# A change to a kernel

A Trainium2 kernel in Tile for eight cores. Each change is traced through the code before it is run; then its result is given, and at the end why.

## The inputs

From the reference program:

~~~python
D_MODEL = 1024
BATCH = 1
SEQ = 1024
DEPTH = 2
N_A_LAYERS = DEPTH // 2
N_B_LAYERS = DEPTH - N_A_LAYERS
CONV_WIDTH = 31
N_HEADS = 8
HEAD_DIM = D_MODEL // N_HEADS // 2
V_DIM = 2 * HEAD_DIM
QK_WIDTH = N_HEADS * 2 * HEAD_DIM
V_WIDTH = N_HEADS * V_DIM
D_FF = -(-(8 * D_MODEL) // (3 * 256)) * 256
Q_BLOCK = 128
EPS = 1e-6
kernel_name = "yoco_conformer_diffattn_alibi"
_drawn_inputs = setup_float32
def setup_float32(seed: int = 0) -> dict:
    key = jax.random.key(0)
    ks = iter(jax.random.split(key, 32))
    f32 = jnp.float32
    def nrm(shape, scale):
        return jax.random.normal(next(ks), shape, f32) * scale
    def gain(shape):
        return 1.0 + nrm(shape, 0.02)
    D = D_MODEL
    return {
        "x": nrm((BATCH, SEQ, D), 1.0),
        "conv_norm_g": gain((N_A_LAYERS, D)),
        "pw1_w": nrm((N_A_LAYERS, D, 2 * D), D ** -0.5),
        "pw1_b": nrm((N_A_LAYERS, 2 * D), 0.02),
        "dw_w": nrm((N_A_LAYERS, CONV_WIDTH, D), CONV_WIDTH ** -0.5),
        "dw_b": nrm((N_A_LAYERS, D), 0.02),
        "conv_ln_g": gain((N_A_LAYERS, D)),
        "conv_ln_b": nrm((N_A_LAYERS, D), 0.02),
        "pw2_w": nrm((N_A_LAYERS, D, D), D ** -0.5),
        "pw2_b": nrm((N_A_LAYERS, D), 0.02),
        "kv_norm_g": gain((D,)),
        "w_k": nrm((D, QK_WIDTH), D ** -0.5),
        "w_v": nrm((D, V_WIDTH), D ** -0.5),
        "attn_norm_g": gain((N_B_LAYERS, D)),
        "w_q": nrm((N_B_LAYERS, D, QK_WIDTH), D ** -0.5),
        "lambda_q1": nrm((N_B_LAYERS, HEAD_DIM), 0.1),
        "lambda_k1": nrm((N_B_LAYERS, HEAD_DIM), 0.1),
        "lambda_q2": nrm((N_B_LAYERS, HEAD_DIM), 0.1),
        "lambda_k2": nrm((N_B_LAYERS, HEAD_DIM), 0.1),
        "subln_g": gain((N_B_LAYERS, V_DIM)),
        "w_o": nrm((N_B_LAYERS, V_WIDTH, D), V_WIDTH ** -0.5),
        "ffn_norm_g": gain((DEPTH, D)),
        "ffn_w1": nrm((DEPTH, D, D_FF), D ** -0.5),
        "ffn_w3": nrm((DEPTH, D, D_FF), D ** -0.5),
        "ffn_w2": nrm((DEPTH, D_FF, D), D_FF ** -0.5),
        "final_norm_g": gain((D,)),
    }
def setup_float32(seed=0):
    import zlib
    import numpy as np
    out = dict(_drawn_inputs(seed))
    spreads = {}
    factors = {'conv_norm_g': 3.462,
     'pw1_b': 2.898,
     'conv_ln_g': 2.968,
     'conv_ln_b': 3.198,
     'kv_norm_g': 4.477,
     'attn_norm_g': 6.401,
     'lambda_k2': 4.003,
     'subln_g': 6.205,
     'ffn_norm_g': 2.88,
     'final_norm_g': 2.812}
    for name, (base, spread) in spreads.items():
        noise = np.random.default_rng([zlib.crc32(name.encode()), seed]).standard_normal(out[name].shape)
        drawn = base * np.exp(spread * noise) if base else spread * noise
        out[name] = __import__('jax').numpy.asarray(drawn.astype(out[name].dtype))
    for name, factor in factors.items():
        out[name] = (out[name] * factor).astype(out[name].dtype)
    return out
def setup_inputs():
    return {k: jnp.asarray(v).astype(jnp.bfloat16) for k, v in setup_float32(0).items()}
~~~

## The kernel

This version passes the check below.

~~~python
import math
from contextlib import ExitStack
import ml_dtypes
import numpy as np
from concourse import bass, mybir
from concourse.libnrt import PhysicalAddress, get_dma_mask_from_physical
from concourse.replica_groups import logical_to_physical_core_id
BF = mybir.dt.bfloat16
F32 = mybir.dt.float32
HF = mybir.dt.float16
ACT = mybir.ActivationFunctionType
ALU = mybir.AluOpType
POOL = mybir.EngineType.Pool
CHIP = [list(range(8))]
D = 1024
KB = 8
T = 128
HALO = 30
TH = T + HALO
UX = T + 28
FFH = 1408
NFB = 11
EPS = 1e-6
LAMBDA_INIT = 0.8 - 0.6 * math.exp(-0.3)
NEG = -1.0e30
def input_shard_spec():
    return {
        "ffn_w1": (None, None, "hbm"),
        "ffn_w3": (None, None, "hbm"),
        "ffn_w2": (None, "hbm", None),
    }
def _percore():
    t = np.zeros((8, 128, 12), np.float32)
    for c in range(8):
        sl = 2.0 ** (-(c + 1.0))
        t[c, :, 0] = 0.0 if c < 1 else 1.0
        t[c, :, 9] = -sl
    return t
def _dist():
    p = np.arange(128, dtype=np.float32)[:, None]
    y = np.arange(1024, dtype=np.float32)[None, :]
    d = y - 896 - p
    return np.where(d <= 0, d, NEG).astype(np.float32)
def _consts():
    c = np.zeros((128, 288), np.float32)
    c[:, 0:128] = np.eye(128)
    for j in range(4):
        c[32 * j : 32 * j + 32, 128:160] = np.eye(32)
    c[:, 160:288] = 1.0
    return c.astype(ml_dtypes.bfloat16)
def kernel(tc, ins, outs):
    nc = tc.nc
    percore = nc.inline_tensor(_percore(), name="percore_tab")
    dist_t = nc.inline_tensor(_dist(), name="dist_tab")
    const_t = nc.inline_tensor(_consts(), name="const_tab")
    with (
        tc.sbuf_pool(name="sb", bufs=1) as sb,
        tc.sbuf_pool(name="wp", bufs=18) as wp,
        tc.sbuf_pool(name="wk", bufs=2) as wk,
        tc.psum_pool(name="pbig", bufs=2) as pbig,
        tc.psum_pool(name="ptp", bufs=4) as ptp,
        ExitStack() as es,
    ):
        ctr = [0]
        def uid():
            ctr[0] += 1
            return ctr[0]
        def big():
            return pbig.tile([128, 2, 512], F32, tag="big", name=f"big{uid()}")
        def bank():
            return ptp.tile([128, 512], F32, tag="tp", name=f"b{uid()}")
        def tpt(shape, dt=HF):
            return ptp.tile(shape, dt, tag="tp", name=f"tp{uid()}")
        def small(n=1):
            return wk.tile([128, n], F32, tag=f"sm{n}", bufs=8, name=f"sm{uid()}")
        recv_x = [sb.tile([128, KB + 1, T], HF, name=f"recv_x{i}") for i in range(2)]
        recv_p = [sb.tile([128, D], HF, name=f"recv_p{i}") for i in range(2)]
        recv_q = sb.tile([128, 8, T], HF, name="recv_q")
        recv_k = sb.tile([128, 8, T], HF, name="recv_k")
        recv_v = sb.tile([128, 8, T], HF, name="recv_v")
        recv_o = sb.tile([128, 8, T], HF, name="recv_o")
        recv_out = sb.tile([128, 4, 8, 256], BF, name="recv_out")
        cc = es.enter_context(
            tc.collective(
                replica_groups=CHIP,
                shared_outs=[t[:] for t in (*recv_x, *recv_p, recv_q, recv_k, recv_v, recv_o, recv_out)],
                sems=12,
            )
        )
        sems = cc.sems
        es.enter_context(tc.manual_schedule())
        sy = nc.sync
        cb = sb.tile([128, 288], BF, name="cb")
        nc.scalar.dma_start(out=cb[:, 0:160], in_=const_t[:, 0:160])
        nc.scalar.preload_act_table(ACT.Silu)
        def wt():
            return wp.tile([128, 2048], BF, tag="w", name=f"w{uid()}")
        def wload(src, after=None):
            t = wt()
            n = src.shape[1] * src.shape[2]
            v = t[:, :n].rearrange("p (k n) -> p k n", k=src.shape[1])
            ld = sy.dma_start(out=v, in_=src)
            if after is not None:
                tc.add_manual_dep(
                    ld.ins, after.ins.name, mybir.DependencyInfo(mybir.DependencyClass.Sync, mybir.DependencyReason.DATA), reason="keep the exchange clear"
                )
            return v
        wrm = sb.tile([128, 512], BF, name="wrm")
        nc.vector.memset(wrm[:], 0.0)
        pw1 = ins["pw1_w"][0].rearrange("(k p) n -> p k n", p=128)
        w_gate0 = wt().rearrange("p (k n) -> p k n", k=KB)
        sy.dma_start(out=w_gate0[:, 0:4, :], in_=pw1[:, 0:4, 1024:1280])
        pid = sy.partition_id()
        xin = ins["x"][0].rearrange("(c p) n -> c p n", p=T)
        xb = sb.tile([128, D], BF, tag="xb", name="xb")
        xh = sb.tile([HALO, D], BF, tag="part", name="xh")
        sy.dma_start(out=xb[:], in_=xin[bass.ds(pid, 1)].rearrange("o p n -> (o p) n"))
        sy.dma_start(out=xh[:], in_=xin[bass.ds((pid + 7) % 8, 1), T - HALO :, :].rearrange("o p n -> (o p) n"))
        ident = cb[:, 0:128]
        istk = cb[:, 128:160]
        ones = cb[:, 160:288]
        dwq = sb.tile([8, 4 * D], BF, tag="shC", name="dwq")
        dwv = dwq[:].rearrange("q (g j c) -> q g j c", g=32, j=4)
        dw = ins["dw_w"][0]
        va = sb.tile([24, 128], BF, name="va")
        rows = sb.tile([1, 2048], BF, tag="shR", name="rows")
        nc.vector.memset(dwv[:, :, 3, :], 0.0)
        nc.gpsimd.dma_start(out=va[0:8, :], in_=ins["conv_norm_g"][0].rearrange("(k p) -> k p", p=128))
        nc.gpsimd.dma_start(out=va[8:24, :], in_=ins["pw1_b"][0].rearrange("(k p) -> k p", p=128))
        for j in range(4):
            n = 8 if j < 3 else 7
            nc.scalar.dma_start(out=dwv[:n, :, j, :], in_=dw[j : j + 4 * (n - 1) + 1 : 4, :].rearrange("q (g c) -> q g c", c=32))
        ident16 = sb.tile([128, 128], HF, name="ident16")
        nc.vector.tensor_copy(ident16[:], ident)
        id32 = sb.tile([128, 128], HF, name="id32")
        nc.vector.tensor_scalar(id32[:], ident, 32.0, None, op0=ALU.mult)
        ones16 = sb.tile([128, 128], HF, name="ones16")
        nc.gpsimd.memset(ones16[:], 1.0)
        hmask = sb.tile([128, TH], HF, name="hmask")
        nc.gpsimd.memset(hmask[:], 1.0)
        uh = sb.tile([128, 8, 160], HF, tag="shU", name="uh")
        nc.gpsimd.memset(uh[:, :, TH:], 0.0)
        mhalf = sb.tile([128, 1], F32, name="mhalf")
        nc.gpsimd.memset(mhalf[:], -0.5)
        vecs = sb.tile([128, 128], BF, name="vecs")
        nc.gpsimd.memset(vecs[:], 0.0)
        sy.dma_start(out=w_gate0[:, 4:8, :], in_=pw1[:, 4:8, 1024:1280])
        w_pw1 = []
        for c in range(4):
            pair = [w_gate0] if c == 0 else [wload(pw1[:, :, 1024 + 256 * c : 1280 + 256 * c])]
            w_pw1.append(pair + [wload(pw1[:, :, 256 * c : 256 * c + 256])])
            if c == 0:
                pc = sb.tile([128, 12], F32, name="pc")
                sy.dma_start(out=pc[:], in_=percore[bass.ds(pid, 1), :, :].rearrange("o p f -> (o p) f"))
        nc.gpsimd.dma_start(out=rows[:, 0:1024], in_=ins["dw_b"][0:1, :])
        nc.gpsimd.dma_start(out=cb[:, 160:], in_=const_t[:, 160:])
        vsrc = [
            (ins["conv_ln_g"][0], 8),
            (ins["conv_ln_b"][0], 8),
            (ins["ffn_norm_g"][0], 8),
            (ins["ffn_norm_g"][1], 8),
            (ins["kv_norm_g"], 8),
            (ins["attn_norm_g"][0], 8),
            (ins["subln_g"][0], 1),
        ]
        off, r0 = [], 0
        for ap, n in vsrc:
            off.append(r0)
            r0 += n
        LG, LB, FG0, FG1, KVG, AG, SG = off
        def rows_w(ap, after=None):
            return [wload(ap[:, 2 * c : min(ap.shape[1], 2 * c + 2), :], after) for c in range((ap.shape[1] + 1) // 2)]
        def cols_w(ap, lo, hi, after=None):
            return [wload(ap[:, 4 * kh : 4 * kh + 4, lo:hi], after) for kh in range(2)]
        for (ap, n), r0 in zip(vsrc, off):
            sy.dma_start(out=vecs[r0 : r0 + n, :], in_=ap.rearrange("(k p) -> k p", p=128))
        sy.dma_start(out=rows[:, 1024:2048], in_=ins["pw2_b"][0:1, :])
        dist = sb.tile([128, D], F32, name="dist")
        sy.dma_start(out=dist[:], in_=dist_t[:, :])
        w_pw2 = rows_w(ins["pw2_w"][0].rearrange("(k p) n -> p k n", p=128))
        def ffn_up_w(l, c, after=None):
            lo, hi = 512 * c, min(FFH, 512 * c + 512)
            return [cols_w(ins[nm][l].rearrange("(k p) n -> p k n", p=128), lo, hi, after) for nm in ("ffn_w1", "ffn_w3")]
        up0 = [ffn_up_w(0, c) for c in range(3)]
        lamv = sb.tile([128, 4, 64], BF, name="lamv")
        for i, nm in enumerate(("lambda_q1", "lambda_k1", "lambda_q2", "lambda_k2")):
            sy.dma_start(out=lamv[:, i, :], in_=ins[nm][0:1, :].broadcast_to([128, 64]))
        fgb = sb.tile([128, D], BF, name="fgb")
        wqkv = {}
        def load_mid(after):
            dn = rows_w(ins["ffn_w2"][0].rearrange("(k p) n -> p k n", p=128), after)
            sy.dma_start(out=fgb[:], in_=ins["final_norm_g"][None, :].broadcast_to([128, D]))
            for nm in ("w_q", "w_k"):
                load_qkv(nm)
            return (dn,)
        def load_qkv(nm, after=None):
            src = (ins[nm][0] if nm == "w_q" else ins[nm]).rearrange("(k p) n -> p k n", p=128)
            wqkv[nm] = [cols_w(src, 512 * c, 512 * c + 512, after) for c in range(2)]
        w_o = []
        def load_late(after):
            load_qkv("w_v", after)
            w_o.extend(rows_w(ins["w_o"][0].rearrange("(k p) n -> p k n", p=128)))
        CG = [(0, 512), (512, 768), (768, 1024)]
        def sq(acc, src, eng, init=0.0):
            n = src.shape[1]
            junk = wk.tile([128, 512], HF, tag="junk" + eng, name=f"junk{uid()}")
            jv = junk[: src.shape[0], :n]
            if eng == "a":
                nc.scalar.activation(jv, src, ACT.Square, accum_out=acc)
            else:
                nc.vector.tensor_tensor_reduce(jv, src, src, 1.0, init, ALU.mult, ALU.add, acc)
        def inv_sqrt(total, np_=128):
            rs = small()
            nc.gpsimd.tensor_tensor(rs[:np_, :], total[:np_, :], mhalf[:np_, :], op=ALU.pow)
            return rs
        def diag(rs, np_=128):
            dg = wk.tile([128, 128], HF, tag="dg", name=f"dg{uid()}")
            nc.vector.tensor_scalar(dg[:np_, :np_], id32[:np_, :np_], rs[:np_, :], None, op0=ALU.mult)
            return dg
        def norm_T1(src, rs):
            dg = diag(rs)
            parts = [(0, 1, bank()[:]), (1, 4, big()[:, 0, :]), (4, 8, big()[:, 0, :])]
            res = []
            for k0, k1, t in parts:
                v = t.rearrange("p (k t) -> p k t", t=128)
                for k in range(k0, k1):
                    nc.tensor.matmul(v[:, k - k0, :], src[:, 128 * k : 128 * k + 128], dg[:], start=True, stop=True)
                res.append((k0, k1, v[:, : k1 - k0, :]))
            return res
        def bcol(ap, n):
            return ap.unsqueeze(2).broadcast_to([128, ap.shape[1], n])
        def bmid(ap, n):
            return ap.unsqueeze(1).broadcast_to([128, n, ap.shape[1]])
        def warm(n, w=None):
            ps = tpt([128, 512], F32)
            for _ in range(n):
                nc.tensor.matmul(ps[:], wrm[:, 0:128] if w is None else w, wrm[:], start=True, stop=True)
        warm(9)
        vpa = tpt([128, 24], BF)
        nc.tensor.transpose(vpa[:], va[:], ident[0:24, 0:24])
        xa_, xb_, xt_, ha_, hb_, ht_ = (small() for _ in range(6))
        sq(xb_[:], xb[:, 512:1024], "v", EPS * D)
        ca = sb.tile([128, 24], F32, name="ca")
        nc.vector.tensor_copy(ca[:], vpa[:])
        hb = sb.tile([128, 8], F32, name="hb")
        nc.vector.tensor_scalar(hb[:], ca[:, 16:24], 0.5, None, op0=ALU.mult)
        xnT = sb.tile([128, KB, TH], HF, tag="shX", name="xnT")
        tA, tB, tH = big(), big(), bank()
        for i, t in enumerate((tA, tB)):
            for k in range(4 * i, 4 * i + 4):
                nc.tensor.matmul(t[:, 0, 128 * (k % 4) : 128 * (k % 4) + 128], xb[:, 128 * k : 128 * k + 128], ident, start=True, stop=True)
        for k in range(8):
            nc.tensor.matmul(tH[:, HALO * k : HALO * k + HALO], xh[:, 128 * k : 128 * k + 128], ident[:HALO, :HALO], start=True, stop=True)
        warm(2)
        sq(xa_[:], xb[:, 0:512], "a")
        nc.vector.tensor_tensor(xnT[:, 0:4, HALO:], tA[:, 0, :].rearrange("p (k t) -> p k t", t=128), bcol(ca[:, 0:4], 128), op=ALU.mult)
        for k in range(4, 8):
            nc.scalar.activation(xnT[:, k, HALO:], tB[:, 0, 128 * (k % 4) : 128 * (k % 4) + 128], ACT.Copy, scale=ca[:, k : k + 1])
        nc.vector.tensor_tensor(xnT[:, :, :HALO], tH[:, : 8 * HALO].rearrange("p (k t) -> p k t", t=HALO), bcol(ca[:, 0:8], HALO), op=ALU.mult)
        nc.gpsimd.tensor_tensor(xt_[:], xa_[:], xb_[:], op=ALU.add)
        rs_x = inv_sqrt(xt_)
        sq(ha_[:HALO, :], xh[:, 0:512], "a")
        sq(hb_[:HALO, :], xh[:, 512:1024], "v", EPS * D)
        nc.gpsimd.tensor_tensor(ht_[:HALO, :], ha_[:HALO, :], hb_[:HALO, :], op=ALU.add)
        rs_h = inv_sqrt(ht_, HALO)
        wr = sb.tile([128, 32, 8], BF, name="wr")
        def wr_rows():
            for g in range(32):
                nc.tensor.matmul(wr_ps[:, g, :], dwq[:, 128 * g : 128 * g + 128], ident[0:8, 0:8], start=True, stop=True)
            nc.vector.tensor_scalar(wr[:], wr_ps, 0.5, None, op0=ALU.mult)
        dg_x = diag(rs_x)
        dg_h = diag(rs_h, HALO)
        rx_ps = tA[:, 1, :]
        wr_ps = tB[:, 1, 0:256].rearrange("p (g q) -> p g q", q=8)
        RX = sb.tile([128, TH], HF, name="RX")
        def rx_rows():
            nc.tensor.matmul(rx_ps[:, HALO:TH], ones16[:], dg_x[:], start=True, stop=True)
            nc.tensor.matmul(rx_ps[:, :HALO], ones16[:HALO, :], dg_h[:HALO, :HALO], start=True, stop=True)
            nc.vector.tensor_copy(RX[:], rx_ps[:, :TH])
        wd = sb.tile([128, 32, 8, 32], HF, tag="shA", name="wd")
        def wd_part(eng, i):
            g0 = 4 * i
            eng.tensor_tensor(
                wd[:, g0 : g0 + 4].rearrange("p g q c -> p (g q) c"),
                wr[:, g0 : g0 + 4].rearrange("p g q -> p (g q)").unsqueeze(2).broadcast_to([128, 32, 32]),
                istk.unsqueeze(1).broadcast_to([128, 32, 32]),
                op=ALU.mult,
            )
        nc.gpsimd.tensor_scalar(hmask[:, :HALO], hmask[:, :HALO], pc[:, 0:1], None, op0=ALU.mult)
        u4 = sb.tile([128, 32, UX], HF, tag="shB", name="u4")
        cps, rps = big(), big()
        cn0 = sb.tile([128, 512], HF, name="cn0")
        def glu_mm(b, s_):
            ps = bank()
            w = w_pw1[b // 2][1 - s_]
            for k in range(KB):
                nc.tensor.matmul(ps[:, :TH], w[:, k, 128 * (b % 2) : 128 * (b % 2) + 128], xnT[:, k, :], start=(k == 0), stop=(k == KB - 1))
            return ps
        def glu_out(b, gate, val):
            gt = wk.tile([128, TH], HF, tag="gt", name=f"gt{b}")
            nc.vector.tensor_tensor(gt[:], gate[:, :TH], RX[:], op=ALU.mult)
            th = wk.tile([128, TH], HF, tag="th", name=f"th{b}")
            nc.scalar.activation(th[:], gt[:], ACT.Tanh, scale=0.5, bias=hb[:, b : b + 1])
            vt = wk.tile([128, TH], HF, tag="vt", name=f"vt{b}")
            nc.vector.tensor_tensor(vt[:], val[:, :TH], RX[:], op=ALU.mult)
            th1 = wk.tile([128, TH], HF, tag="th1", name=f"th1{b}")
            nc.vector.scalar_tensor_tensor(th1[:], th[:], 1.0, hmask[:], op0=ALU.add, op1=ALU.mult)
            nc.vector.scalar_tensor_tensor(uh[:, b, :TH], vt[:], ca[:, 8 + b : 9 + b], th1[:], op0=ALU.add, op1=ALU.mult)
        def replicate(b):
            if b == 6:
                rb = [bank(), bank()]
                dst = [t[:] for t in rb]
            else:
                dst = [rps[:, 0, :], rps[:, 1, :]]
            for rp in range(2):
                for r in range(2):
                    r32 = 32 * (2 * rp + r)
                    for j in range(4):
                        nc.tensor.matmul(
                            dst[rp][32 * j : 32 * j + 32, r * UX : r * UX + UX], ident16[:, r32 : r32 + 32], uh[:, b, j : j + UX], start=True, stop=True
                        )
            if b == 6:
                for rp in range(2):
                    (nc.scalar.copy if rp else nc.vector.tensor_copy)(
                        u4[:, 4 * b + 2 * rp : 4 * b + 2 * rp + 2, :].rearrange("p g x -> p (g x)"), dst[rp][:, 0 : 2 * UX]
                    )
                return
            nc.scalar.copy(
                u4[:, 4 * b : 4 * b + 4, :].rearrange("p (a g) x -> p a (g x)", a=2), rps[:, :, 0 : 2 * UX]
            )
        c67 = []
        def conv(b):
            if b == 6:
                c67.append(bank())
            o = c67[0][:, 0:256] if b >= 6 else cps[:, b // 4, : 512 if b < 4 else 256]
            lo = 0 if b < 4 else 4 if b < 6 else 6
            last = {0: 3, 4: 5, 6: 7}[lo]
            if b == lo:
                nc.tensor.matmul(o, ones[0:1, :], rows[:, 128 * lo : 128 * last + 128], start=True, stop=False)
            for g in range(4 * b, 4 * b + 4):
                c = 32 * (g - 4 * lo)
                for q in range(8):
                    nc.tensor.matmul(o[:, c : c + 32], u4[:, g, 4 * q : 4 * q + T], wd[:, g, q, :], start=False, stop=(b == last and g % 4 == 3 and q == 7))
        st = wk.tile([128, 4, 6], F32, tag="st", name="st")
        g0 = glu_mm(0, 1)
        g1 = glu_mm(1, 1)
        v0 = glu_mm(0, 0)
        rx_rows()
        glu_out(0, g0, v0)
        v1 = glu_mm(1, 0)
        wr_rows()
        for i in range(8):
            wd_part(nc.gpsimd, i)
        bias = dist
        nc.gpsimd.tensor_scalar(bias[:], dist[:], pc[:, 9:10], None, op0=ALU.mult)
        glu_out(1, g1, v1)
        g2 = glu_mm(2, 1)
        g3 = glu_mm(3, 1)
        replicate(0)
        glu_out(2, g2, glu_mm(2, 0))
        replicate(1)
        glu_out(3, g3, glu_mm(3, 0))
        conv(0)
        for b in range(4, 8):
            gate = glu_mm(b, 1)
            glu_out(b, gate, glu_mm(b, 0))
            replicate(b - 2)
            conv(b - 3)
            if b == 6:
                for i in range(2):
                    nc.vector.bn_stats(st[:, i, :], cps[:, 0, 256 * i : 256 * i + 256])
                nc.scalar.copy(cn0[:], cps[:, 0, :])
        replicate(6)
        conv(5)
        replicate(7)
        conv(6)
        nc.vector.bn_stats(st[:, 2, :], cps[:, 1, 0:256])
        conv(7)
        vps = tpt([128, 128], BF)
        nc.tensor.transpose(vps[:], vecs[:], ident)
        warm(4)
        nc.vector.bn_stats(st[:, 3, :], c67[0][:, 0:256])
        mv = wk.tile([128, 2], F32, tag="mv", name="mv")
        nc.vector.bn_aggr(mv[:], st[:])
        lt, negmu = small(), small()
        nc.vector.tensor_scalar(lt[:], mv[:, 1:2], 1024.0, EPS * D, op0=ALU.mult, op1=ALU.add)
        nc.vector.tensor_scalar(negmu[:], mv[:, 0:1], -1.0, None, op0=ALU.mult)
        lrs = inv_sqrt(lt)
        cn = sb.tile([128, D], HF, tag="x16", name="cn")
        nc.scalar.activation(cn[:, 512:768], cps[:, 1, 0:256], ACT.Identity, bias=negmu[:])
        nc.scalar.activation(cn[:, 768:1024], c67[0][:, 0:256], ACT.Identity, bias=negmu[:])
        nc.vector.tensor_scalar(cn[:, 0:512], cn0[:], mv[:, 0:1], None, op0=ALU.subtract)
        cols = sb.tile([128, 128], F32, name="cols")
        nc.vector.tensor_copy(cols[:], vps[:])
        sg = sb.tile([128, 1], F32, name="sg")
        sT = sb.tile([128, KB, T], HF, tag="shY", name="sT")
        pw2_ps = [bank() for _ in range(3)]
        for p, (lo, hi) in zip(pw2_ps, CG):
            nc.tensor.matmul(p[:, : hi - lo], ones[0:1, :], rows[:, 1024 + lo : 1024 + hi], start=True, stop=False)
        for k0, k1, v in norm_T1(cn[:], lrs):
            for k in range(k0, k1):
                nc.scalar.activation(sT[:, k, :], v[:, k - k0, :], ACT.Silu, scale=cols[:, LG + k : LG + k + 1], bias=cols[:, LB + k : LB + k + 1])
        nc.vector.tensor_scalar(sg[:], cols[:, SG : SG + 1], 1.0 - LAMBDA_INIT, None, op0=ALU.mult)
        CGF = [(0, 512), (512, 896), (896, 1024)]
        def proj_rows(lhs_t, wts, ps=None, cg=CG):
            biased = ps is not None
            ps = ps or [bank() for _ in cg]
            flat = [w[:, kk, :] for w in wts for kk in range(w.shape[1])]
            for p, (lo, hi) in zip(ps, cg):
                for k, w in enumerate(flat):
                    nc.tensor.matmul(p[:, : hi - lo], lhs_t[:, k, :], w[:, lo:hi], start=(k == 0 and not biased), stop=(k == len(flat) - 1))
            return ps
        def proj_res(lhs_t, wts, base, xout, gsets, name, ps=None, hook=None):
            biased = ps is not None
            ps = ps or [bank() for _ in CG]
            flat = [w[:, kk, :] for w in wts for kk in range(w.shape[1])]
            nk = len(flat)
            x16 = sb.tile([128, D], HF, tag="x16", name=f"x16{name}")
            tA, tB = big(), big()
            parts = [(0, 4, tA[:, 0, :]), (4, 6, tB[:, 0, :]), (6, 8, tB[:, 1, :])]
            acc = [small() for _ in range(4)]
            def mm(g, k0, k1):
                lo, hi = CG[g]
                for k in range(k0, k1):
                    mmi = nc.tensor.matmul(ps[g][:, : hi - lo], lhs_t[:, k, :], flat[k][:, lo:hi], start=(k == 0 and not biased), stop=(k == nk - 1))
                    if hook is not None and (g, k) == (0, 5):
                        hook(mmi)
            def add(g):
                lo, hi = CG[g]
                nc.vector.tensor_tensor(x16[:, lo:hi], ps[g][:, : hi - lo], base[:, lo:hi], op=ALU.add)
            def rest(g):
                lo, hi = CG[g]
                nc.vector.tensor_tensor(xout[:, lo:hi], ps[g][:, : hi - lo], base[:, lo:hi], op=ALU.add)
            def tr(i):
                k0, k1, v = parts[i]
                for k in range(k0, k1):
                    nc.tensor.matmul(v[:, 128 * (k - k0) : 128 * (k - k0) + 128], x16[:, 128 * k : 128 * k + 128], ident16[:], start=True, stop=True)
            def ev(i, s, eng="v"):
                k0, k1, v = parts[i]
                gb, o = gsets[s]
                if eng == "v":
                    nc.vector.tensor_tensor(
                        o[:, k0:k1, :], v[:, : 128 * (k1 - k0)].rearrange("p (k t) -> p k t", t=128), bcol(cols[:, gb + k0 : gb + k1], 128), op=ALU.mult
                    )
                else:
                    for k in range(k0, k1):
                        nc.scalar.activation(o[:, k, :], v[:, 128 * (k - k0) : 128 * (k - k0) + 128], ACT.Copy, scale=cols[:, gb + k : gb + k + 1])
            if biased:
                mm(0, 0, 4)
                mm(1, 0, 4)
                mm(0, 4, nk)
            else:
                mm(0, 0, nk)
            add(0)
            sq(acc[0][:], x16[:, 0:512], "a")
            mm(1, 4 if biased else 0, nk)
            add(1)
            sq(acc[1][:], x16[:, 512:768], "a")
            if biased:
                mm(2, 0, 4)
            tr(0)
            ev(0, 0)
            mm(2, 4 if biased else 0, nk)
            add(2)
            tr(1)
            ev(1, 0, "a")
            sq(acc[2][:], x16[:, 768:1024], "a")
            rest(0)
            st = {}
            def mid():
                tr(2)
                ev(2, 0)
                nc.vector.tensor_scalar(acc[3][:], acc[0][:], acc[1][:], EPS * D, op0=ALU.add, op1=ALU.add)
                tot = small()
                nc.gpsimd.tensor_tensor(tot[:], acc[3][:], acc[2][:], op=ALU.add)
                st["rs"] = inv_sqrt(tot)
                if len(gsets) > 1:
                    ev(0, 1)
                st["dg"] = diag(st["rs"])
                rest(1)
                rest(2)
                if len(gsets) > 1:
                    ev(1, 1, "a")
                    ev(2, 1, "a")
            def rows_r(dst):
                nc.tensor.matmul(tA[:, 1, 0:128], ones16[:], st["dg"][:], start=True, stop=True)
                nc.vector.tensor_copy(dst, tA[:, 1, 0:128])
            return mid, rows_r, st
        def mm_cols(ps, wsel, xt, nb, mid=None, late=None):
            if mid is None:
                seq = [(b, k) for b in range(nb) for k in range(KB)]
            else:
                seq = [(b, k) for k0, k1 in ((0, 4), (4, 6), (6, 8)) for b in range(nb) for k in range(k0, k1)]
            for i, (b, k) in enumerate(seq):
                if mid is not None and i == 4 * nb:
                    mid()
                if late is not None and i == 16:
                    late()
                mmi = nc.tensor.matmul(
                    ps[:, 128 * b : 128 * b + 128], wsel[k // 4][:, k % 4, 128 * b : 128 * b + 128], xt[:, k, :],
                    start=(i == 0), stop=(i == len(seq) - 1),
                )
            return mmi
        def pair_send(dst, src, sem):
            for arm in tc.SwitchCoreId([POOL], n=128):
                peer = arm.logical ^ 1
                pd = logical_to_physical_core_id(peer, 0, trn_type="TRN2")
                pa = PhysicalAddress.from_phys(pd)
                cc.remote_dma(
                    dst, src, remote_sem=sem, pid=pa.pnc, routing_id=arm.pa.rid,
                    dma_engine_mask=get_dma_mask_from_physical(arm.pa.phys, pd),
                )
            cc.wait_inc(sem, 16, acquire=[dst])
        def ffn(l, lhs, wts, base, xres, up, dn, rx, rp, s0, s1, hook=None, ps=None):
            mine = sb.tile([128, KB + 1, T], HF, name=f"xfT{l}")
            mid, rows_r, _ = proj_res(lhs, wts, base, xres, [(FG0 if l == 0 else FG1, mine)], f"f{l}", ps)
            hts = [sb.tile([128, NFB, T], HF, tag=f"ht{w}", name=f"ht{l}_{w}") for w in range(2)]
            for who, c in ((0, 0), (0, 1), (1, 0), (1, 1), (0, 2), (1, 2)):
                xt, ht = (mine, rx)[who], hts[who]
                nb = min(4, NFB - 4 * c)
                n = 128 * nb
                first = (who, c) == (0, 0)
                pg = bank()
                mm_cols(pg, up[c][0], xt, nb, mid if first else None)
                R = bmid(xt[:, KB, :], nb)
                pv = bank()
                mmi = mm_cols(pv, up[c][1], xt, nb, late=(lambda: rows_r(mine[:, KB, :])) if first else None)
                if first:
                    pair_send(rx[:], mine[:], s0)
                if dn is None and (who == 1 or l == 0):
                    dn = hook(mmi)
                gs = wk.tile([128, 512], F32, tag="gs", bufs=1, name=f"gs{l}_{who}_{c}")
                nc.vector.tensor_tensor(gs[:, :n].rearrange("p (b t) -> p b t", t=T), pg[:, :n].rearrange("p (b t) -> p b t", t=T), R, op=ALU.mult)
                sl = wk.tile([128, 512], HF, tag="sl", name=f"sl{l}_{who}_{c}")
                nc.scalar.activation(sl[:, :n], gs[:, :n], ACT.Silu)
                sr = wk.tile([128, 512], F32, tag="sr", bufs=1, name=f"sr{l}_{who}_{c}")
                nc.vector.tensor_tensor(sr[:, :n].rearrange("p (b t) -> p b t", t=T), sl[:, :n].rearrange("p (b t) -> p b t", t=T), R, op=ALU.mult)
                nc.vector.tensor_tensor(ht[:, 4 * c : 4 * c + nb, :].rearrange("p b t -> p (b t)"), sr[:, :n], pv[:, :n], op=ALU.mult)
            ps = proj_rows(hts[1], dn[0])
            part = sb.tile([128, D], HF, tag="part", name=f"part{l}")
            for p, (lo, hi) in zip(ps, CG):
                (nc.vector.tensor_copy if lo else nc.scalar.copy)(part[:, lo:hi], p[:, : hi - lo])
            pair_send(rp[:], part[:], s1)
            nc.vector.tensor_tensor(xres[:], xres[:], rp[:], op=ALU.add)
            return hts[0], dn
        negm = sb.tile([128, 8, 2], F32, name="negm")
        ls = sb.tile([128, 8, 2], F32, name="ls")
        lsum = sb.tile([128, 2], F32, name="lsum")
        lexp = sb.tile([128, 2], F32, name="lexp")
        nlam = sb.tile([128, 1], F32, name="nlam")
        attA = sb.tile([128, 3072], HF, tag="shC", name="attA")
        qk_s = attA[:, 0:2048].rearrange("p (w s f) -> p w s f", w=2, s=8)
        v_s = attA[:, 2048:3072].rearrange("p (s f) -> p s f", s=8)
        attB = sb.tile([128, 2048], HF, tag="shB", name="attB")
        o_s, oT = (attB[:, 1024 * i : 1024 * i + 1024].rearrange("p (s f) -> p s f", s=8) for i in range(2))
        x1 = sb.tile([128, D], F32, tag="xa", name="x1")
        h0, dn0 = ffn(0, sT, w_pw2, xb, x1, up0, None, recv_x[0], recv_p[0], sems[0], sems[1], hook=load_mid, ps=pw2_ps)
        (dn0,) = dn0
        x2 = sb.tile([128, D], F32, tag="xc", name="x2")
        xq = sb.tile([128, KB, T], HF, tag="shX", name="xq")
        xkv = sb.tile([128, KB, T], HF, tag="shU", name="xkv")
        mid, rows_r, st_q = proj_res(h0, dn0, x1, x2, [(AG, xq), (KVG, xkv)], "q", hook=load_late)
        RQ = sb.tile([128, T], HF, name="RQ")
        for c in range(2):
            junk = wk.tile([128, 512], HF, tag="junkv", name=f"ljunk{c}")
            nc.vector.tensor_tensor_reduce(
                junk[:, :64], lamv[:, 2 * c, :], lamv[:, 2 * c + 1, :], 1.0, 0.0, ALU.mult, ALU.add, lsum[:, c : c + 1]
            )
        for s, (nm, xt) in enumerate((("w_q", xq), ("w_k", xkv))):
            pair = [bank(), bank()]
            for hh in range(2):
                mm_cols(
                    pair[hh], wqkv[nm][hh], xt, 4, mid if s == 0 and hh == 0 else None, (lambda: rows_r(RQ[:])) if s == 0 and hh == 1 else None
                )
                if s == 0 and hh == 0:
                    continue
                for h2 in ((0, 1) if s == 0 else (hh,)):
                    nc.vector.scalar_tensor_tensor(
                        qk_s[:, s, 4 * h2 : 4 * h2 + 4, :], pair[h2][:].rearrange("p (b t) -> p b t", b=4), -0.125 if s == 0 else 1.0, bmid(RQ[:], 4),
                        op0=ALU.mult, op1=ALU.mult,
                    )
            rv = (recv_q, recv_k)[s]
            inc = cc.remote_dma_broadcast_einops(rv[:], qk_s[:, s], remote_sem=sems[(2, 9)[s]], rearrange="R p S f -> S p R f")
            cc.wait_inc(sems[(2, 9)[s]], inc, acquire=[rv[:]])
        rv32 = small()
        nc.gpsimd.tensor_scalar(rv32[:], st_q["rs"][:], 32.0, None, op0=ALU.mult)
        nc.scalar.preload_act_table(ACT.Exp)
        up1 = []
        v_ps = [bank(), bank()]
        def v_mm(hh, k0, k1):
            for k in range(k0, k1):
                nc.tensor.matmul(v_ps[hh][:], xkv[:, k, :], wqkv["w_v"][hh][k // 4][:, k % 4, :], start=(k == 0), stop=(k == KB - 1))
            if k1 == KB:
                nc.scalar.activation(v_s[:, 4 * hh : 4 * hh + 4, :].rearrange("p b t -> p (b t)"), v_ps[hh][:], ACT.Copy, scale=rv32[:])
        v_mm(0, 0, KB)
        nc.scalar.activation(lexp[:], lsum[:], ACT.Exp)
        att = sb.tile([128, 12288], HF, tag="shA", name="att")
        xs_t = [att[:, 2048 * j : 2048 * j + 2048].bitcast(F32) for j in range(3)]
        p_t = [att[:, 6144 + 2048 * j : 8192 + 2048 * j].rearrange("p (c n) -> p c n", c=2) for j in range(2)]
        pT_t = [att[:, 10240 + 1024 * j : 11264 + 1024 * j] for j in range(2)]
        oss = sb.tile([128, 8], F32, name="oss")
        ors = sb.tile([128, 8], F32, name="ors")
        rl = sb.tile([128, 8, 2], F32, name="rl")
        s_ps = [big(), big()]
        qorder = [5, 7, 6, 4, 3, 1, 2, 0]
        vec_copy = {(1, 0), (3, 0), (4, 1), (5, 1), (6, 1), (7, 0), (7, 1)}
        rank_of = {i: m for m, i in enumerate(qorder)}
        vec_diag = {qorder[-1], qorder[-2]}
        z_ps, a_ps = {}, {}
        def S(i, c):
            flat = s_ps[c][:].rearrange("p a b -> p (a b)")
            for kb0 in range(0, i + 1, 4):
                kb1 = min(i + 1, kb0 + 4)
                mmi = nc.tensor.matmul(
                    flat[:, 128 * kb0 : 128 * kb1], recv_q[64 * c : 64 * c + 64, i, :], recv_k[64 * c : 64 * c + 64, kb0:kb1, :], start=True, stop=True
                )
                if not up1:
                    up1.append(ffn_up_w(1, 0, mmi))
        def xs(i, c):
            return xs_t[(2 * rank_of[i] + c) % 3][:, : 128 * (i + 1)]
        def X(i, c):
            n, y0 = 128 * (i + 1), 896 - 128 * i
            flat = s_ps[c][:].rearrange("p a b -> p (a b)")
            nc.vector.tensor_tensor_reduce(xs(i, c), flat[:, :n], bias[:, y0 : y0 + n], 1.0, -NEG, ALU.add, ALU.min, negm[:, i, c : c + 1])
        def P(i):
            return p_t[rank_of[i] % 2]
        def E(i, c):
            nc.scalar.activation(
                P(i)[:, c, : 128 * (i + 1)], xs(i, c), ACT.Exp, scale=-1.0, bias=negm[:, i, c : c + 1], accum_out=ls[:, i, c : c + 1]
            )
        dgs = {}
        def R(i):
            if not dgs:
                nc.vector.tensor_scalar(nlam[:], lexp[:, 1:2], lexp[:, 0:1], -LAMBDA_INIT, op0=ALU.subtract, op1=ALU.add)
                nc.vector.tensor_scalar(idl[:], ident16[:], nlam[:], None, op0=ALU.mult)
            nc.vector.reciprocal(rl[:, i, :], ls[:, i, :])
            dgs[i] = wk.tile([128, 128], HF, tag="dg", name=f"dg{uid()}")
            eng = nc.vector if i in vec_diag else nc.gpsimd
            eng.tensor_scalar(dgs[i][:], idl[:], ls[:, i, 0:1], rl[:, i, 1:2], op0=ALU.mult, op1=ALU.mult)
        def Z(i, h):
            z = z_ps[i, h] = bank()
            for kb in range(4 * h, min(i + 1, 4 * h + 4)):
                for c, mul in enumerate((ident16, dgs[i])):
                    nc.tensor.matmul(
                        z[:, 128 * (kb % 4) : 128 * (kb % 4) + 128], P(i)[:, c, 128 * kb : 128 * kb + 128], mul[:], start=(c == 0), stop=(c == 1)
                    )
        def pT(i):
            return pT_t[rank_of[i] % 2]
        def G(i, h):
            lo, n = 512 * h, 128 * min(4, i + 1 - 4 * h)
            (nc.vector.tensor_copy if (i, h) in vec_copy else nc.scalar.copy)(pT(i)[:, lo : lo + n], z_ps[i, h][:, :n])
        def A(i):
            a_ps[i] = tpt([128, 128], F32)
            for kb in range(i + 1):
                mmi = nc.tensor.matmul(a_ps[i][:], pT(i)[:, 128 * kb : 128 * kb + 128], recv_v[:, kb, :], start=(kb == 0), stop=(kb == i))
            if len(up1) == 1:
                up1.append(ffn_up_w(1, 1, mmi))
        def W(i):
            junk = wk.tile([128, 512], HF, tag="junka", name=f"junk{uid()}")
            nc.scalar.activation(junk[:, :128], a_ps[i][:], ACT.Square, scale=rl[:, i, 0:1], accum_out=oss[:, i : i + 1])
        def N(i):
            t = small()
            nc.gpsimd.tensor_scalar(t[:], oss[:, i : i + 1], 1.0 / 128, EPS, op0=ALU.mult, op1=ALU.add)
            nc.gpsimd.tensor_tensor(ors[:, i : i + 1], t[:], mhalf[:], op=ALU.pow)
        def O(i):
            nc.vector.tensor_scalar(o_s[:, i, :], a_ps[i][:], ors[:, i : i + 1], rl[:, i, 0:1], op0=ALU.mult, op1=ALU.mult)
        def send_v():
            inc = cc.remote_dma_broadcast_einops(recv_v[:], v_s, remote_sem=sems[3], rearrange="R p S f -> S p R f")
            cc.wait_inc(sems[3], inc, acquire=[recv_v[:]])
        idl = sb.tile([128, 128], F32, tag="x16", name="idl")
        order = """S5a S5b X5a F1 X5b S7a E5a F2 X7a E5b S7b F3 X7b E7a S6a F4 R5 X6a E7b S6b Z50 X6b
        Z51 G50 S4a R7 E6a G51 S4b X4a Z70 VC E6b X4b A5 Z71 W5 R6 G70 S3a E4a S3b N5 G71
        Z60 E4b X3a A7 O5 G60 Z61 R4 X3b W7 S1a E3a G61 N7 S1b Z40 E3b X1b Z41 A6 X1a G40
        R3 O7 S2a E1a S2b X2a Z30 W6 G41 E1b X2b N6 A4 E2a S0a R1 G30 S0b W4 O6 E2b Z10
        N4 X0b A3 X0a E0b R2 G10 W3 O4 E0a N3 A1 Z20 R0 W1 O3 G20 N1 Z00 A2 G00 W2
        O1 N2 A0 W0 N0 O2 O0"""
        steps = {"S": S, "X": X, "E": E, "R": R, "Z": Z, "G": G, "A": A, "W": W, "N": N, "O": O}
        for tok in order.split():
            f, a = tok[0], tok[1:]
            if f == "F":
                v_mm(1, 2 * int(a) - 2, 2 * int(a))
                if a == "4":
                    send_v()
            elif f in "SXE":
                steps[f](int(a[0]), "ab".index(a[1]))
            elif f in "ZG":
                steps[f](int(a[0]), int(a[1]))
            elif f != "V":
                steps[f](int(a))
        inc = cc.remote_dma_broadcast_einops(recv_o[:], o_s, remote_sem=sems[4], rearrange="R p S f -> S p R f")
        cc.wait_inc(sems[4], inc, acquire=[recv_o[:]])
        warm(6)
        warm(5, o_s[:, qorder[-1], :])
        nc.scalar.preload_act_table(ACT.Silu)
        for h in range(4):
            tp = bank()[:, 0 : 2 * T] if h % 2 == 0 else big()[:, 0, 0 : 2 * T]
            for k in range(2):
                tr = nc.tensor.matmul(tp[:, T * k : T * k + T], recv_o[:, 2 * h + k, :], ident16[:], start=True, stop=True)
                if len(up1) == 2:
                    up1.append(ffn_up_w(1, 2, tr))
            dst = oT[:, 2 * h : 2 * h + 2, :].rearrange("p k t -> p (k t)")
            if h % 2:
                nc.scalar.activation(dst, tp, ACT.Copy, scale=sg[:])
            else:
                nc.vector.tensor_scalar(dst, tp, sg[:], None, op0=ALU.mult)
        x3 = sb.tile([128, D], F32, tag="xa", name="x3")
        dn_src = ins["ffn_w2"][1].rearrange("(k p) n -> p k n", p=128)
        h1, dn1 = ffn(
            1, oT, w_o, x2, x3, up1, None, recv_x[1], recv_p[1], sems[5], sems[6], hook=lambda i: (rows_w(dn_src, i),)
        )
        (dn1,) = dn1
        ps = proj_rows(h1, dn1, cg=CGF)
        x4 = sb.tile([128, D], F32, tag="xc", name="x4")
        y = sb.tile([128, D], BF, tag="shY", name="y")
        a, b, c = small(), small(), small()
        xg = att[:, 0:2048].bitcast(F32)
        def gain(lo, hi):
            nc.vector.scalar_tensor_tensor(xg[:, lo:hi], x4[:, lo:hi], 32.0, fgb[:, lo:hi], op0=ALU.mult, op1=ALU.mult)
        prev = EPS * D
        for acc, p, (lo, hi) in zip((a, b, c), ps, CGF):
            nc.vector.tensor_tensor(x4[:, lo:hi], p[:, : hi - lo], x3[:, lo:hi], op=ALU.add)
            sq(acc[:], x4[:, lo:hi], "v", prev)
            prev = acc[:]
            if lo == 0:
                gain(lo, hi)
        rs = inv_sqrt(c)
        gain(512, 896)
        gain(896, 1024)
        for h in range(4):
            sl = slice(256 * h, 256 * h + 256)
            if h % 2:
                nc.scalar.activation(y[:, sl], xg[:, sl], ACT.Copy, scale=rs[:])
            else:
                nc.vector.tensor_scalar(y[:, sl], xg[:, sl], rs[:], None, op0=ALU.mult)
        osem = (sems[7], sems[8], sems[10], sems[11])
        outv = outs[0][0].rearrange("(r p) n -> p r n", p=128)
        for arm in tc.SwitchCoreId([POOL], n=512):
            lg = arm.logical
            pd = logical_to_physical_core_id(lg - lg % 8, arm.node_id_4, trn_type="TRN2")
            pa = PhysicalAddress.from_phys(pd)
            for h in range(4):
                cc.remote_dma(
                    recv_out[:, h, lg % 8, :], y[:, 256 * h : 256 * h + 256], remote_sem=osem[h], pid=pa.pnc, routing_id=arm.pa.rid,
                    dma_engine_mask=get_dma_mask_from_physical(arm.pa.phys, pd),
                )
        pg = nc.partition_id()
        with tc.If(pg == 0):
            nc.sync.dma_start(out=outv[:, 0, :], in_=y[:])
            for h in range(4):
                sl = slice(256 * h, 256 * h + 256)
                cc.wait_inc(osem[h], 96, acquire=[recv_out[:, h]])
                nc.sync.dma_start(out=outv[:, 1:, sl], in_=recv_out[:, h, 1:])
~~~

## The check

Each version is built for the chip and then run in the instruction-level simulator with its race detector on. The run must end, and the outputs must be finite and agree with the reference within bounds. A version can fail by a data race, a semaphore race, a deadlock, NaN or inf, wrong values, a read of memory that it has not written, or a refusal by the build. The simulator fills memory that was never written with NaN and refuses most reads of bytes that still belong to an earlier tile. Tile gives a tile its slot at its first write; tiles of one tag take their slots in the order in which the code first writes them, while other ready work may be reordered; a deadlock over slots is found when the kernel is built.

## Change 1, to the kernel above

~~~diff
--- before.py
+++ after.py
@@ -738,7 +738,7 @@
             lg = arm.logical
             pd = logical_to_physical_core_id(lg - lg % 8, arm.node_id_4, trn_type="TRN2")
             pa = PhysicalAddress.from_phys(pd)
-            for h in range(4):
+            for h in range(4 if lg % 8 else 0):
                 cc.remote_dma(
                     recv_out[:, h, lg % 8, :], y[:, 256 * h : 256 * h + 256], remote_sem=osem[h], pid=pa.pnc, routing_id=arm.pa.rid,
                     dma_engine_mask=get_dma_mask_from_physical(arm.pa.phys, pd),
@@ -748,5 +748,5 @@
             nc.sync.dma_start(out=outv[:, 0, :], in_=y[:])
             for h in range(4):
                 sl = slice(256 * h, 256 * h + 256)
-                cc.wait_inc(osem[h], 96, acquire=[recv_out[:, h]])
+                cc.wait_inc(osem[h], 84, acquire=[recv_out[:, h]])
                 nc.sync.dma_start(out=outv[:, 1:, sl], in_=recv_out[:, h, 1:])
~~~

### Trace

1. The hunks.
   - Hunk 1: the loop in each `SwitchCoreId([POOL], n=512)` arm becomes `range(4 if lg % 8 else 0)`. Arms with `lg % 8 == 0` issue none of their four `cc.remote_dma` calls. This touches `recv_out[:, h, 0, :]`, the read of `y`, and `osem` (`sems[7], sems[8], sems[10], sems[11]`).
   - Hunk 2: `cc.wait_inc(osem[h], 96, ...)` becomes 84 for each h. The acquired view is still `recv_out[:, h]`. No pool tag, shape or PSUM bank changes.

2. Which sends go? `pd = logical_to_physical_core_id(lg - lg % 8, ...)` names core 0 of the chip. On one chip lg runs over 0..7.
   - lg=0: `range(0)`, no send.
   - lg=1: h=0..3, writing `recv_out[:, h, 1, :]`.
   - lg=4: slot 4. lg=7: slot 7.

   Each `osem[h]` loses exactly one sender, core 0 to itself, and keeps seven.

3. Does anyone read the slot that is no longer written? The reader is `nc.sync.dma_start(out=outv[:, 1:, sl], in_=recv_out[:, h, 1:])`, which takes slots 1..7. Row block 0 comes from `nc.sync.dma_start(out=outv[:, 0, :], in_=y[:])`, local to core 0. Slot 0 was a dead copy, and the acquired view, though it includes slot 0, is only a declared range. No NaN arises from the data side.

4. Does dropping the send disturb `y`? The arm's DMA only read `y`. Its writers are the two `scalar.activation` and two `vector.tensor_scalar` calls, and the remaining core-0 reader is the `sync` DMA, which Tile orders after those writers. This closes.

5. How much does each sender add? The old constant was 96 for eight senders. 96 / 8 = 12, and 7 x 12 = 84, which is evidently where the new number comes from. Is 12 the contribution of every sender? Test it on `pair_send`: one `cc.remote_dma` per core, with `dma_engine_mask=get_dma_mask_from_physical(arm.pa.phys, pd)`, followed by `cc.wait_inc(sem, 16, acquire=[dst])`. For logical core 1, `peer = arm.logical ^ 1` is 0, so the mask is that of the pair (core 1, core 0).

6. The final gather from lg=1 uses the same source, the same destination core 0 and the same mask function. Both transfers span 128 partitions. So core 1 adds 16 to each `osem[h]`, by the count that `pair_send` waits for, and a uniform 12 is refuted. The contributions are unequal, depending on the mask for each physical pair.

7. Resolve 96 on that basis. The Trainium skill's DMA page states that a semaphore counts the engines that participate, each posting +1, and that only the full count means that all data landed. With masks as the count, four senders at 16 and four at 8 give 64 + 32 = 96. The architecture page gives two dies per chip, hence four cores per die, which fits near senders on 16 engines and far senders on 8. The mask function's body is left out, so this split is an inference. Core 1 at 16 rests on printed lines.

8. What does the removed self-send contribute? For 84 to be exact, it must be 12 while core 1 gives 16. A core writing to itself is the nearest route, and no printed line narrows its mask below that of its neighbour. With 16 for self, the seven remaining senders give 96 - 16 = 80 per semaphore.

9. Run the wait on core 0: `osem[0]` climbs 16 (core 1), then the other near and far senders, to 80 at the last arrival. The wait asks for 84. Each `osem[h]` is used once, with no other sender: `sems[0..6]` and `sems[9]` serve the earlier exchanges. No increment remains to supply the missing 4, so h=0 never gets past its wait and the output DMA behind it is not issued.

10. Other possibility: if self gave 8, 88 would arrive and 84 could be met before the last sender landed, which is a race rather than a hang. The printed lines make a smaller self mask less natural than 16. An arm with no instruction for lg=0 could also trouble the builder, but nothing printed requires an arm to hold an instruction.

11. Weighing: dropping the dead self copy is sound for data, but the new constant assumes equal senders, and `pair_send` contradicts that with 16. The expected total of 80 falls short of 84 on every schedule, so core 0 should stall at `osem[0]`. The remaining doubt is the unseen self mask: 12 would pass and less would race. The forecast is a hang.

Verdict before the run: it deadlocks (chance of passing: 17 in 100).

### Result

The version deadlocked.

~~~text
concourse.bass_interp.DeadlockException: Deadlock detected!
 Core 0 deadlocked waiting for Sem97 (barrier_Pool_Activation_PE_DVE_SP_release), sem=0 is_ge 1 in instruction I-9672
 Core 0 deadlocked waiting for Sem96 (barrier_Pool_Activation_PE_DVE_SP_gather), sem=3 is_ge 4 in instruction I-9678
~~~

## Trying a fix

Steps 8 and 9 found it. The printed gather count, 3 of 4 on Sem96, leaves one engine of core 0 short of the barrier, likely SP behind `osem[0]`; Sem97 at 0 follows. No `osem` line is printed. The wait's 84 needs to be the inferred 80.

~~~diff
--- before.py
+++ after.py
@@ -749,4 +749,4 @@
             for h in range(4):
                 sl = slice(256 * h, 256 * h + 256)
-                cc.wait_inc(osem[h], 84, acquire=[recv_out[:, h]])
+                cc.wait_inc(osem[h], 80, acquire=[recv_out[:, h]])
                 nc.sync.dma_start(out=outv[:, 1:, sl], in_=recv_out[:, h, 1:])
~~~

If the dropped self-send gave 16 of the 96, exactly 80 arrive on each semaphore, so all seven needed slots have landed when the output DMA starts. A hang at 84 already rules out a self-send of 12 or less. The risks are a self count of 13 to 15, which would race at 80, and an empty arm for core 0 being a separate cause of the stall. Both look small, so a pass is expected. Chance of passing: 88 in 100.

The patched version passed the check.

The pass confirms 80 for the seven remaining senders and shows that core 0's arm may be empty; the patched version was not run on a chip. The try took 80, and so a self-send of 16, from the unprinted mask function, and the run bears it out. The patch cures the fault: each output read awaits every sender. It gives up no part of the change, and all four waits share the mended line.

## Why change 1 failed

Rule: a wait must not name more than the remaining senders add. It may name less only where each increment left out is ordered after the wait or after the increments that the wait counts. Nothing orders the senders of this gather so, and here the count must be exactly their total. Each remote DMA carries a `dma_engine_mask` for its physical pair, so a sender's share need not be the average. Before the change the awaited count was the full total of all eight senders, which held the `nc.sync` read of `recv_out` until every slot had landed. A chip would be harmed too: the debugging page of the Trainium skill lists unsatisfiable semaphore waits as a cause of hangs.

The trace in hindsight. Steps 5 to 9 decided it. One false statement is in step 9: "h=0 never gets past its wait". Here `cc.wait_inc` executes nothing; the later `nc.sync` DMA that reads `recv_out` is what waits for 84. The stall and its arithmetic are unchanged.

Step 7's split and step 8's self count of 16 rested on the unprinted mask function. The pass of the patched version with 80, beside the pass of the kernel with 96, settles the self count and rules out step 10's 88 and step 11's self count of 12. The near and far split itself remains inferred.

To carry over. When one sender is dropped from a gather whose remote DMAs carry per-pair engine masks, subtract that sender's own increment from the awaited total, not the average. Test the average against another wait in the kernel that counts a single sender.
